# A change to a kernel

A Trainium2 kernel in Tile. Each change is traced through the code before it is run; then its result is given, and at the end why.

## The inputs

From the reference program:

~~~python
D_MODEL = 1024
BATCH = 1
SEQ = 256
DEPTH = 2
D_MIX = D_MODEL
D_FF = 2816
NSA_HEADS = 8
NSA_KV_GROUPS = 2
NSA_HEAD_DIM = 64
NSA_GROUP_SIZE = NSA_HEADS // NSA_KV_GROUPS
NSA_OUT = NSA_HEADS * NSA_HEAD_DIM
NSA_KV_DIM = NSA_KV_GROUPS * NSA_HEAD_DIM
CMP_BLOCK = 32
CMP_STRIDE = 16
SLC_BLOCK = 64
SLC_TOPK = 8
WINDOW = 512
Q_BLOCK = 128
POOL_WINDOWS = (2, 4, 8, 16)
POOL_GROUPS = 4
POOL_GROUP_DIM = 64
POOL_DIM = POOL_GROUPS * POOL_GROUP_DIM
GLA_HEADS = 4
GLA_KEY_DIM = 32
GLA_VAL_DIM = 64
GLA_GATE_RANK = 16
GLA_TAU = 16.0
GLA_CHUNK = 64
GLA_QK = GLA_HEADS * GLA_KEY_DIM
GLA_OUT = GLA_HEADS * GLA_VAL_DIM
IN_SPLITS = (NSA_OUT, NSA_KV_DIM, NSA_KV_DIM, NSA_KV_DIM, NSA_KV_DIM, NSA_KV_DIM, NSA_KV_DIM,
             3 * NSA_HEADS, POOL_DIM, GLA_QK, GLA_QK, GLA_OUT, GLA_GATE_RANK, GLA_OUT)
D_IN = NSA_OUT + 6 * NSA_KV_DIM + 3 * NSA_HEADS + POOL_DIM + 2 * GLA_QK + 2 * GLA_OUT + GLA_GATE_RANK
ALPHA = (2.0 * DEPTH) ** 0.25
LN_EPS = 1e-5
def setup_inputs(seed=0):
    out = dict(first_inputs(seed))
    for name, value in second_inputs(seed + 1).items():
        if name != "x":
            out[name + "_2"] = value
    return out
def setup_inputs(seed=0):
    import zlib
    import numpy as np
    out = dict(_drawn_inputs(seed))
    spreads = {}
    factors = {'gla_ba': 4.08, 'gla_norm_g': 3.192}
    for name, (base, spread) in spreads.items():
        noise = np.random.default_rng([zlib.crc32(name.encode()), seed]).standard_normal(out[name].shape)
        drawn = base * np.exp(spread * noise) if base else spread * noise
        out[name] = __import__('jax').numpy.asarray(drawn.astype(out[name].dtype))
    for name, factor in factors.items():
        out[name] = (out[name] * factor).astype(out[name].dtype)
    return out
~~~

## The kernel

This version passes the check below. Parts that the changes do not touch are left out, as marked.

~~~python
import math
from contextlib import contextmanager
import numpy as np
import concourse.bass as bass
import concourse.tile as tile
from concourse import mybir
from concourse._compat import with_exitstack
F32 = mybir.dt.float32
F32R = mybir.dt.float32r
BF16 = mybir.dt.bfloat16
I32 = mybir.dt.int32
AF = mybir.ActivationFunctionType
ALU = mybir.AluOpType
AX = mybir.AxisListType
PSUM = bass.MemoryType.PSUM
P = 128
T = 256
NT = 2
D = 1024
KD = D // P
HB = 512
ALPHA = 4.0 ** 0.25
LN_EPS = 1e-5
UNIT = 2048
# ... lines 25 to 30 left out
ROPE_THETA = np.float32(500000.0)
RMS_EPS = 1e-6
def host_consts():
    i = np.arange(P)
    tok = np.arange(T)
    parts = {"eye": np.eye(P)}
    parts["causal"] = np.where(i[None, :] <= i[:, None], 0.0, NEG)
    ends = 16 * np.arange(16) + 31
    cmpm = np.where((ends[None, :] <= tok[:, None]) & (np.arange(16)[None, :] < 15), 0.0, NEG)
    parts["cmpm"] = np.concatenate([np.tile(cmpm[t * P:(t + 1) * P], (1, 8)) for t in range(NT)], axis=1)
    reset = np.ones((P, T))
    reset[:, ::64] = 0.0
    parts["reset"] = reset
    parts["rsel"] = (i // 16 % 2 * 4 + i // 32)[:, None] == np.arange(8)[None, :]
    parts["hsel"] = i[:, None] // 32 == np.arange(4)[None, :]
    parts["glam"] = (i[:, None] // 64 == i[None, :] // 64) & (i[:, None] <= i[None, :])
    band = np.zeros((4, T, T))
# ... lines 48 to 50 left out
            band[g, t, t] -= 1.0
    bt = band.transpose(2, 0, 1)
    parts["band"] = np.stack([bt[:P, :, :P], bt[:P, :, P:], bt[P:, :, P:]], axis=1).reshape(P, -1)
    parts["after"] = np.concatenate([np.where(i[None, :] > i[:, None], 0.0, NEG),
                                     np.where(i[None, :] >= i[:, None], 0.0, NEG)], axis=1)
    sel = np.zeros((P, 8, P))
    for q in range(8):
        sel[q:24:8, q] = 1.0
    parts["sel"] = sel.reshape(P, -1)
    lev = []
    for z in LEVELS:
        lev.append((i[:, None] // z == i[None, :] // z) & (i[:, None] % z < z // 2) & (i[None, :] % z >= z // 2))
    parts["levels"] = np.concatenate(lev, axis=1)
    parts["b32"] = i[:, None] // 32 == np.arange(4)[None, :]
    parts["par"] = np.stack([i // 32 % 2 == 0, i // 32 % 2 == 1, i // 64 == 0, i // 64 == 1], axis=1)
    reset2 = np.ones((P, T))
    reset2[:, ::P] = 0.0
    parts["reset2"] = reset2
    sgn = np.ones((P, 1))
    sgn[8:16] = -1.0
    parts["sgn"] = sgn
    parts["last"] = np.tile(i[:, None] == P - 1, (1, P))
# ... lines 73 to 80 stand in the diff
        pos[k] = (at, v.shape[1])
        at += v.shape[1]
    return np.concatenate([v.astype(np.float32) for v in parts.values()], axis=1), pos
class Core:
    def __init__(self, ctx, tc, aps):
        self.tc, self.nc, self.a = tc, tc.nc, aps
        pool = lambda name, bufs, **k: ctx.enter_context(tc.tile_pool(name=name, bufs=bufs, **k))
        self.cp = pool("cp", 1)
        self.raw = pool("raw", 2)
        self.wp = pool("wp", 3)
        self.wx = None
        self.xp = pool("xp", 1)
        self.sp = pool("sp", 4)
        self.pm = pool("pm", 4, space=PSUM)
        self.turn = 0
        nc = self.nc
        self.pos = aps["pos"]
        self.eye = self.const("eye")
        with self.phase("init", 2):
            self.init()
    def init(self):
        nc = self.nc
        self.eyeb = self.cp.tile([P, P], BF16, name="eyeb")
        nc.vector.tensor_copy(self.eyeb, self.eye)
# ... lines 105 to 107 left out
        for t, k in ((self.causal, "causal"), (self.cmpm, "cmpm"), (self.glam, "glam")):
            nc.vector.tensor_copy(t, self.const(k, tmp=True))
        self.rsel = self.const("rsel")
        self.hsel = self.const("hsel")
        self.chunkm = self.cp.tile([P, P], BF16, name="chunkm")
        nc.vector.tensor_copy(self.chunkm, self.const("chunkm", tmp=True))
        self.after = self.cp.tile([P, 2 * P], BF16, name="after")
        nc.vector.tensor_copy(self.after, self.const("after", tmp=True))
        self.sel = self.cp.tile([24, 8, P], BF16, name="sel")
        nc.vector.tensor_copy(self.sel, self.const("sel", tmp=True)[:24].rearrange("p (q m) -> p q m", q=8))
        for k in ("b32", "par", "sgn", "last", "ones", "rope"):
            setattr(self, k, self.const(k))
    def const_ap(self, name):
        at, n = self.pos[name]
        return self.a["consts"][:, at:at + n]
    def const(self, name, tmp=False):
        at, n = self.pos[name]
# ... lines 125 to 128 left out
    def phase(self, name, t4=0, t2=0, t1=0, npy=4):
        with self.tc.tile_pool(name=name, bufs=1, reuse_waits="tile") as p, self.tc.tile_pool(name=name + "_ps", bufs=4, space=PSUM, reuse_waits="tile") as ps:
            old = getattr(self, "gp", None), getattr(self, "nt", None), getattr(self, "py", None), getattr(self, "npy", 4)
            self.gp, self.nt, self.py, self.npy = p, (t4, t2, t1), ps, npy
            yield p
            self.gp, self.nt, self.py, self.npy = old
    @contextmanager
    def more_weights(self, name):
        with self.tc.tile_pool(name=name, bufs=3, reuse_waits="tile") as p:
# ... lines 138 to 140 left out
    def t4(self, shape, name, dt=F32):
        return self.gp.tile(shape, dt, tag="t4", name=name, bufs=self.nt[0])
    def t2(self, shape, name, dt=F32):
        return self.gp.tile(shape, dt, tag="t2", name=name, bufs=self.nt[1])
    def t1(self, shape, name, dt=F32):
        return self.gp.tile(shape, dt, tag="t1", name=name, bufs=self.nt[2])
    def s(self, shape, name):
        return self.sp.tile(shape, F32, tag="s", name=name, bufs=36)
    def ps(self, name="pm", tag=None):
        if tag is None:
            self.turn = 1 - self.turn
            tag = ("ya", "yb")[self.turn]
        return self.pm.tile([P, HB], F32, tag=tag, name=name, bufs=2)
    def psy(self, name="py", tag="py"):
        return self.py.tile([P, HB], F32, tag=tag, name=name, bufs=self.npy if tag == "py" else 4 - self.npy)
    def unit(self, parts, shape, wp=None, soft=False):
# ... lines 157 to 160 left out
        hi = wp.tile([P, UNIT], F32R, name="whi")
        lo = wp.tile([P, UNIT], F32R, name="wlo")
# ... lines 163 to 176 left out
    def kunit(self, w, c0, n, soft=False):
        return self.unit([(ALL3, self.kcols(w, c0, n))], (KD, n), soft=soft)
    def runit(self, w, r0, nr, wp=None):
        return self.unit([(ALL3, w[r0:r0 + nr * P, :].rearrange("(a p) c -> p a c", p=P))], (nr, D), wp)
    def mm_b(self, out, w, x, c0, n=P):
        nc = self.nc
        (wh, wl), (xh, xl) = w, x
        for k in range(KD):
            for i, (a, b) in enumerate(((wh, xh), (wh, xl), (wl, xh))):
                nc.tensor.matmul(out, a[:, k, c0:c0 + n], b[:, k, :], start=(k == 0 and i == 0),
                                 stop=(k == KD - 1 and i == 2))
    def mm_a(self, out, x, t, w, c0, n):
        nc = self.nc
        (wh, wl), (xh, xl) = w, x
        ts = slice(t * P, (t + 1) * P)
        for k in range(KD):
            for i, (a, b) in enumerate(((xh, wh), (xh, wl), (xl, wh))):
                nc.tensor.matmul(out, a[:, k, ts], b[:, k, c0:c0 + n], start=(k == 0 and i == 0),
                                 stop=(k == KD - 1 and i == 2))
    def split(self, hi, lo, src):
        nc = self.nc
        nc.scalar.activation(hi, src, AF.Copy)
        nc.vector.tensor_tensor(lo, src, hi.bitcast(F32), op=ALU.subtract)
    def new_xT(self):
        return (self.xp.tile([P, KD, T], F32R, name="xTh"), self.xp.tile([P, KD, T], F32R, name="xTl"))
    def to_xT(self, xT, x, t):
        nc = self.nc
        for half in range(2):
            ps = self.psy()
            for j in range(4):
                k = 4 * half + j
                nc.tensor.transpose(ps[:, j * P:(j + 1) * P], x[:, k * P:(k + 1) * P], self.eye)
            s = slice(4 * half, 4 * half + 4)
            ts = slice(t * P, (t + 1) * P)
            self.split(xT[0][:, s, ts], xT[1][:, s, ts], ps.rearrange("p (k t) -> p k t", k=4))
    def rows(self, src, n, name):
        t = self.t4([P, n], name)
        self.nc.sync.dma_start(t, bass.AP(tensor=src.tensor, offset=src.offset, ap=[[0, P], [1, n]]))
        return t
    def rstd(self, var, eps, n=1, scale=1.0):
        nc = self.nc
        t = lambda name: self.s([P, n], name)
        v, y, h, e = t("rv"), t("ry"), t("rh"), t("re")
        nc.vector.tensor_scalar(v, var, scale, eps, op0=ALU.mult, op1=ALU.add)
        nc.vector.tensor_scalar(y.bitcast(I32), v.bitcast(I32), -0.5, float(0x5F3759DF), op0=ALU.mult, op1=ALU.add)
        nc.vector.tensor_scalar(h, v, -0.5, None, op0=ALU.mult)
        for _ in range(3):
            if n == 1:
                nc.vector.scalar_tensor_tensor(e, y, y, h, op0=ALU.mult, op1=ALU.mult)
            else:
                nc.vector.tensor_tensor(e, y, y, op=ALU.mult)
# ... lines 228 to 234 stand in the diff
        nc.vector.tensor_copy(b[:, 0], cols)
        nc.vector.tensor_tensor(d, cols, b[:, 0], op=ALU.subtract)
# ... lines 237 to 243 stand in the diff
        return r
    def ln(self, x, t, ys, coef, g, b):
        nc = self.nc
        v = self.gp.tile([P, D], F32, tag="nv", name="lnv", bufs=3)
        st = self.s([P, 2, 6], "st")
        nc.scalar.activation(v, x[:, t], AF.Copy, scale=ALPHA)
        for h in range(2):
            s = slice(h * HB, (h + 1) * HB)
            nc.vector.scalar_tensor_tensor(v[:, s], ys[t][h], coef, v[:, s], op0=ALU.mult, op1=ALU.add)
            nc.vector.bn_stats(st[:, h], v[:, s])
        mv = self.s([P, 2], "mv")
        nc.vector.bn_aggr(mv, st)
        nm = self.s([P, 1], "nm")
        nc.scalar.activation(nm, mv[:, 0:1], AF.Copy, scale=-1.0)
        for h in range(2):
            s = slice(h * HB, (h + 1) * HB)
            nc.scalar.activation(v[:, s], v[:, s], AF.Identity, bias=nm)
        r = self.rstd(mv[:, 1:2], LN_EPS)
        for h in range(2):
            s = slice(h * HB, (h + 1) * HB)
            nc.vector.scalar_tensor_tensor(v[:, s], v[:, s], r, g[:, s], op0=ALU.mult, op1=ALU.mult)
            nc.vector.tensor_tensor(x[:, t, s], v[:, s], b[:, s], op=ALU.add)
    def rms_out(self, x, t, ys, g):
        nc = self.nc
        sq = self.gp.tile([P, D], F32, tag="nv", name="sq", bufs=3)
        s2 = self.s([P, 2], "s2")
        for h in range(2):
            nc.scalar.activation(sq[:, h * HB:(h + 1) * HB], ys[t][h], AF.Square, accum_out=s2[:, h:h + 1])
        ss = self.s([P, 1], "ss")
        nc.vector.tensor_tensor(ss, s2[:, 0:1], s2[:, 1:2], op=ALU.add)
        r = self.rstd(ss, RMS_EPS, 1, 1.0 / D)
        for h in range(2):
            s = slice(h * HB, (h + 1) * HB)
            nc.vector.scalar_tensor_tensor(sq[:, s], ys[t][h], r, g[:, s], op0=ALU.mult, op1=ALU.mult)
            nc.vector.tensor_tensor(x[:, t, s], x[:, t, s], sq[:, s], op=ALU.add)
    def rms_in(self, x, t, g, xT):
        nc = self.nc
        sq = self.gp.tile([P, D], F32, tag="nv", name="sq", bufs=3)
        s2 = self.s([P, 2], "s2")
        for h in range(2):
            s = slice(h * HB, (h + 1) * HB)
# ... lines 285 to 292 left out
    def down_j(self, ys, h, w, j, t, first, last):
        nc = self.nc
        (hh, hl), (wh, wl) = h, w
        ts = slice(t * P, (t + 1) * P)
# ... lines 297 to 300 left out
    def downs(self, ys, units, first, last, tiles=(0, 1)):
# ... lines 302 to 312 left out
        ps = self.psy()
# ... lines 314 to 336 left out
    def products(self, u, xT, a, ps):
        if a:
            for t in range(NT):
                self.mm_a(ps[:, t * 256:(t + 1) * 256], xT, t, u, 0, 256)
        else:
            for j in range(2):
                self.mm_b(ps[:, j * T:(j + 1) * T], u, xT, j * P)
    def swiglu(self, xT, wg, wu, wd, F, post):
        nc = self.nc
        def up(c, a):
            pp = []
            for w in (wg, wu):
                u = self.kunit(w, c * 256, 256, soft=a)
                pp.append(self.ps(tag=("ya", "yb")[c % 2]) if a else self.psy())
# ... lines 351 to 360 left out
            ps = self.ps(tag=("ya", "yb")[c // 2 % 2]) if a else self.psy()
# ... lines 362 to 371 left out
def token_mix_in(c, xT, l, mp):
    nc, a = c.nc, c.a
    W = a["w_in"][l]
    oh, ol = new_mo(c)
    dma = nc.sync.dma_start
    def m(shape, name, bufs=1, dt=F32):
        return mp.tile(shape, dt, name=name, bufs=bufs)
    def bank(tag, bufs):
        return c.py.tile([P, HB], F32, tag=tag, name=tag, bufs=bufs)
    chain = lambda: bank("ch", 1)
    def by_tokens(u, name, eng, tag="ya"):
        ps = c.ps(tag=tag)
        c.products(u, xT, True, ps)
        o = m([P, NT, 256], name)
        p3 = ps.rearrange("p (t c) -> p t c", t=NT)
# ... lines 387 to 391 left out
    two = lambda c0, c1: [((slice(None), slice(None), slice(0, P)), c.kcols(W, c0, P)),
                          ((slice(None), slice(None), slice(P, 2 * P)), c.kcols(W, c1, P))]
# ... lines 394 to 398 left out
    per = m([32, P], "per")
# ... lines 400 to 412 left out
    ng = m([P, 256], "gng")
    dma(ng, bass.AP(tensor=a["gla_norm_g"].tensor, offset=a["gla_norm_g"].offset + l * 256, ap=[[0, P], [1, 256]]))
# ... lines 415 to 422 left out
    pm = c.ps(tag="ya")
# ... lines 424 to 431 left out
    nc.scalar.activation(ab, ab, AF.Exp, scale=-1.0)
    nc.scalar.activation(ab, ab, AF.Ln, bias=1.0)
# ... lines 434 to 443 left out
    nc.scalar.activation(eb, bc, AF.Exp, scale=1.0 / 16)
    nc.scalar.activation(en, bc, AF.Exp, scale=-1.0 / 16)
# ... lines 446 to 449 left out
    pg = chain()
# ... lines 451 to 456 left out
    pqk = c.ps(tag="ya")
# ... lines 458 to 461 left out
    pc = c.ps(tag="ya")
# ... lines 463 to 474 left out
    pk = c.ps(tag="ya")
# ... lines 476 to 478 left out
    qT = m([P, 4, T], "qT")
# ... lines 480 to 482 left out
        pq = c.ps(tag="ya")
# ... lines 484 to 496 left out
    pk = chain()
# ... lines 498 to 513 left out
    for t in range(NT):
        ts = slice(t * P, (t + 1) * P)
        pa = chain()
        nc.tensor.matmul(pa, kt[:, ts], qbd[:, t].rearrange("p h i -> p (h i)"), start=True, stop=True)
        at = m([P, 4, P], "at")
        nc.gpsimd.memset(at, 0.0)
        nc.vector.copy_predicated(at, c.glam[:, None, :].to_broadcast([P, 4, P]), pa.rearrange("p (h i) -> p h i", h=4))
        po = chain()
# ... lines 522 to 529 left out
    def compress():
        pp = chain()
        nc.tensor.transpose(pp[:, :32], per, c.eye[:32, :32])
        nc.vector.tensor_copy(Z[:, :, 2, 0:32:2], pp[:, :32].rearrange("p (i j) -> p i j", i=2))
        for i in range(2):
# ... lines 535 to 537 left out
            pb = c.s([64, 1], "pb")
# ... lines 539 to 544 left out
            if i == 0:
                for g in range(2):
                    rows = slice(g * 64, g * 64 + 64)
                    nc.tensor.matmul(p2[rows, :16], w2[i], gh[:, 0, g, :], start=True, stop=True)
                for g in range(2):
                    rows = slice(g * 64, g * 64 + 64)
# ... lines 551 to 559 left out
        p3 = po.rearrange("p (h d) -> p h d", h=8)
# ... lines 561 to 564 left out
    def attend(br, t):
        k, v = ksw[:, br - 1], vsw[:, :, (br - 1) * P:br * P]
        L = (t + 1) * P
        nh = 512 // L
        ts = slice(t * P, (t + 1) * P)
        den = c.s([P, 8], "den")
        po = c.ps(tag="yb")
        units = [(r0, g) for r0 in range(0, 4, nh) for g in range(2)]
        for i, (r0, g) in enumerate(units):
            rows = slice(g * 64, g * 64 + 64)
            sc = bank("sc", 2)
            for j in range(nh):
                nc.tensor.matmul(sc[:, j * L:(j + 1) * L], qT[rows, r0 + j, ts], k[rows, :L], start=True, stop=False)
                nc.tensor.matmul(sc[:, j * L + t * P:(j + 1) * L], c.eyeb, c.causal, start=False, stop=True)
            nm = c.s([P, 4], "nm")
            nc.vector.tensor_reduce(nm[:, :nh], sc.rearrange("p (h s) -> p h s", h=nh), axis=AX.X, op=ALU.max,
                                    negate=True)
            p = m([P, HB], "p", 3)
            for j in range(nh):
                h = g * 4 + r0 + j
                nc.scalar.activation(p[:, j * L:(j + 1) * L], sc[:, j * L:(j + 1) * L], AF.Exp, bias=nm[:, j:j + 1],
                                     accum_out=den[:, h:h + 1])
            yield
            pt = bank("pt", 1)
            for s in range(t + 1):
                for j in range(nh):
                    nc.tensor.transpose(pt[:, (s * nh + j) * P:(s * nh + j + 1) * P],
                                        p[:, j * L + s * P:j * L + (s + 1) * P], c.eye)
            pT = m([P, HB], "pT", 3)
            if g:
                nc.vector.tensor_copy(pT, pt)
            else:
                nc.scalar.activation(pT, pt, AF.Copy)
            for j in range(nh):
                h = g * 4 + r0 + j
                for s in range(t + 1):
                    nc.tensor.matmul(po[:, h * 64:h * 64 + 64], pT[:, (s * nh + j) * P:(s * nh + j + 1) * P], v[:, s, rows],
                                     start=(s == 0), stop=(s == t))
        combine(br, t, den, po, br == 2, False)
        yield
    def compressed(t):
        ts = slice(t * P, (t + 1) * P)
        sc = bank("sc", 2)
# ... lines 608 to 611 left out
        nm = c.s([P, 8], "nmc")
        nc.vector.tensor_reduce(nm, s3, axis=AX.X, op=ALU.max)
# ... lines 614 to 617 left out
        den = c.s([P, 8], "denc")
# ... lines 619 to 621 left out
        nc.vector.tensor_scalar(gd, den, 0.0, None, op0=ALU.is_equal)
        nc.vector.tensor_tensor(den, den, gd, op=ALU.add)
        yield
        pt = bank("pt", 1)
# ... lines 626 to 628 left out
        po = c.ps(tag="yb")
        nc.tensor.matmul(po, pcT, vblk.rearrange("p h d -> p (h d)"), start=True, stop=True)
        combine(0, t, den, po, False, True)
        pt = bank("pt", 1)
# ... lines 633 to 644 left out
    def gla_gate():
        pr = c.ps(tag="ya")
# ... lines 647 to 656 left out
        pt = chain()
# ... lines 658 to 661 left out
        pp = chain()
# ... lines 663 to 672 left out
        py = chain()
# ... lines 674 to 683 left out
def out_proj(c, o, units, post):
    ys = []
    oh, ol = o
# ... lines 687 to 693 left out
def bcast(c, src, n, name, off=0):
    t = c.t4([P, n], name) if n > 256 else c.t1([P, n], name)
    c.nc.sync.dma_start(t, bass.AP(tensor=src.tensor, offset=src.offset + off, ap=[[0, P], [1, n]]))
    return t
def log1pexp(c, out, ab, n):
    c.nc.scalar.activation(out, ab, AF.Exp, scale=-1.0)
    c.nc.scalar.activation(out, out, AF.Ln, bias=1.0)
# ... lines 701 to 703 left out
def gdn_in(c, xT, j, mp):
    nc, a = c.nc, c.a
    W = a["gdn_w_in_2"][j]
    oh, ol = new_mo(c)
    dma = nc.sync.dma_start
    def m(shape, name, bufs=1, dt=F32):
        return mp.tile(shape, dt, name=name, bufs=bufs)
# ... lines 711 to 714 left out
    ng = m([P, P], "ng")
    dma(ng, bass.AP(tensor=a["gdn_norm_g_2"].tensor, offset=a["gdn_norm_g_2"].offset + j * P, ap=[[0, P], [1, P]]))
# ... lines 717 to 722 left out
    bias = c.s([16, 1], "bias")
# ... lines 724 to 731 left out
    pg = c.ps()
    c.mm_b(pg[:16, :T], ug, xT, 0, 16)
    gx = m([16, T], "ks")
    l1 = m([16, T], "vn")
# ... lines 736 to 738 left out
    nc.vector.scalar_tensor_tensor(gx, gx, 0.0, l1, op0=ALU.max, op1=ALU.add)
    nc.vector.tensor_scalar(gx, gx, coef, None, op0=ALU.mult)
    nc.vector.tensor_tensor_scan(gx[:8], reset2, gx[:8], 0.0, op0=ALU.mult, op1=ALU.add)
    pg = c.psy()
# ... lines 743 to 756 left out
        ps = c.ps()
# ... lines 758 to 767 left out
    def project(f):
        kq = m([P, 2, 4, T], "kq", 2)
        vT = m([P, 4, T], "vT", 2)
        for i, b0 in ((0, 8), (1, 0)):
            for r in range(2):
                conv_silu(b0 + 4 * f + 2 * r, kq[:, i, 2 * r:2 * r + 2])
        for r in range(2):
            conv_silu(16 + 4 * f + 2 * r, vT[:, 2 * r:2 * r + 2])
        return kq, vT
    def inverse(f, kq):
        hs = slice(4 * f, 4 * f + 4)
        pn = c.psy()
        for i in range(2):
            for h in range(4):
                if h % 2 == 0:
                    sq = m([P, 2, T], "sq")
# ... lines 784 to 791 left out
        row = m([P, 2, 8], "row", 2)
# ... lines 793 to 804 left out
        E = m([P, 8, 2, P], "E", 2)
        rows = [c.rows_of(row[:, i]) for i in range(2)]
        for h in range(4):
            pb = c.psy()
            pk = c.psy()
            for t in range(NT):
                q = h * 2 + t
                ts = slice(t * P, (t + 1) * P)
# ... lines 813 to 817 left out
                nc.scalar.activation(E[:, q], pb[:, t * 256:(t + 1) * 256].rearrange("p (i s) -> p i s", i=2), AF.Exp,
                                     bias=cj[:, q:q + 1])
# ... lines 820 to 823 left out
        both = (0, 1)
        def level(z):
            def one(g):
# ... lines 827 to 888 left out
    def values(f, kq, vT, xi, E, ex, kst):
# ... lines 890 to 901 left out
        pk = c.psy()
# ... lines 903 to 932 left out
        nc.vector.tensor_tensor(o1[:, :, 1, :], o1[:, :, 1, :], p1, op=ALU.add)
        o8 = o1.rearrange("p h t v -> p (h t) v")
        s8 = c.s([P, 8], "s8")
        for r in range(2):
            osq = m([P, 4, P], "sq")
            nc.scalar.activation(osq, o8[:, 4 * r:4 * r + 4], AF.Square)
            nc.vector.tensor_reduce(s8[:, 4 * r:4 * r + 4], osq, axis=AX.X, op=ALU.add)
        r = c.rstd(s8, RMS_EPS, 8, 1.0 / P)
        nc.vector.tensor_tensor(o8, o8, r[:, :, None].to_broadcast([P, 8, P]), op=ALU.mult)
        return o1
    def gates(f):
        zs = []
        for p in (2 * f, 2 * f + 1):
            u = c.kunit(W, 3072 + 256 * p, 256)
            ps = c.ps()
            for t in range(NT):
                c.mm_a(ps[:, t * 256:(t + 1) * 256], xT, t, u, 0, 256)
            z = m([P, 4, P], "z", 2)
            nc.scalar.activation(z, mats(ps, 4), AF.Silu)
            nc.gpsimd.tensor_tensor(z, z, ng[:, None, :].to_broadcast([P, 4, P]), op=ALU.mult)
            zs.append(z.rearrange("p (t h) v -> p h t v", t=2))
        return zs
    def finish(f, o1, zs):
        for r in range(2):
            pt = c.psy()
            for h in range(2):
                nc.vector.tensor_tensor(o1[:, 2 * r + h], o1[:, 2 * r + h], zs[r][:, h], op=ALU.mult)
                for t in range(NT):
                    q = h * 2 + t
                    nc.tensor.transpose(pt[:, q * P:(q + 1) * P], o1[:, 2 * r + h, t, :], c.eye)
            b = slice(4 * f + 2 * r, 4 * f + 2 * r + 2)
            c.split(oh[:, b, :], ol[:, b, :], pt.rearrange("p (h t) -> p h t", h=2))
    kq0 = project(0)
    i0 = inverse(0, kq0[0])
    kq1 = project(1)
    z0 = gates(0)
    i1 = inverse(1, kq1[0])
    finish(0, values(0, *kq0, *i0), z0)
    z1 = gates(1)
    o1 = values(1, *kq1, *i1)
# ... lines 973 to 1215 stand in the diff
    second = [k for i in range(4) for k in ((("gdn", "mlstm", "diff")[i % 3], i, i // 3), ("mlp", i, 0))]
    return first + second
@with_exitstack
def tile_two_blocks(ctx, tc, aps, out, first=0, last=99):
    nc = tc.nc
    c = Core(ctx, tc, aps)
    x = c.cp.tile([P, NT, D], F32, name="x")
    for t in range(NT):
        nc.sync.dma_start(x[:, t], aps["x"][0, t * P:(t + 1) * P, :])
    subs = list(enumerate(sublayers(aps)))[first:last]
    ng2 = aps["norm_g_2"]
    def gains(n):
        r = []
        if n < 6:
            r = [c.rows(aps[k][n // 3, n % 3], D, k) for k in ("ln_g", "ln_b")]
        else:
            r = [c.rows(ng2[(n - 6) // 2, 2 * (n % 2) + 1], D, "g1")]
        if n + 1 >= 6 and n + 1 < 14:
            r.append(c.rows(ng2[(n - 5) // 2, 2 * ((n + 1) % 2)], D, "g0"))
        return r
    def ender(n, g, xT):
        def post(t, ys):
# ... lines 1238 to 1243 left out
            elif n + 1 < 6:
# ... lines 1245 to 1248 left out
    xT = c.new_xT()
    with c.phase("first", 2):
        for t in range(NT):
            if first < 6:
                c.to_xT(xT, x[:, t], t)
            else:
                c.rms_in(x, t, c.rows(ng2[(first - 6) // 2, 2 * (first % 2)], D, "g0"), xT)
    for n, (kind, l, j) in subs:
        o = None
        if kind == "mix":
            o = token_mix(c, xT, l)
            W = aps["w_out"][l]
            units = [(b, (lambda b=b: c.runit(W, b * P, 2))) for b in (4, 6, 0, 2)]
        elif kind in ("gdn", "mlstm", "diff"):
            if kind == "diff":
                o, W = diff(c, xT, j, 0.8 - 0.6 * math.exp(-0.3 * l)), aps["diff_w_out_2"][j]
            else:
                o, W = (gdn if kind == "gdn" else mlstm)(c, xT, j), aps[kind + "_w_out_2"][j]
# ... lines 1267 to 1283 left out
def kernel(**inputs):
# ... lines 1285 to 1289 left out
    for name in _INS + ["consts"]:
        v = np.ascontiguousarray(inputs[name] if name in inputs else consts)
        arrays[f"in_{name}_dram"] = v
        aps[name] = nc.dram_tensor(f"in_{name}_dram", v.shape, mybir.dt.from_np(v.dtype), kind="ExternalInput").ap()
# ... lines 1294 to 1298 left out
~~~

## The check

Each version is built for the chip and then run in the instruction-level simulator with its race detector on. The run must end, and the outputs must be finite and agree with the reference within bounds. A version can fail by a data race, a semaphore race, a deadlock, NaN or inf, wrong values, a read of memory that it has not written, or a refusal by the build. The simulator fills memory that was never written with NaN and refuses most reads of bytes that still belong to an earlier tile. Tile gives a tile its slot at its first write; tiles of one tag take their slots in the order in which the code first writes them, while other ready work may be reordered; a deadlock over slots is found when the kernel is built.

## Change 1, to the kernel above

~~~diff
--- before.py
+++ after.py
@@ -73,8 +73,8 @@
     parts["ones"] = np.ones((P, P))
     inv = ROPE_THETA ** (-np.arange(0, 16, 2, dtype=np.float32) / np.float32(16))
     ang = tok.astype(np.float32)[:, None] * inv[None, :].astype(np.float32)
-    cs = np.stack([np.cos(ang), np.sin(ang)], axis=1)
-    parts["rope"] = cs.reshape(NT, P, 16).transpose(1, 0, 2).reshape(P, 32)
+    cs = np.stack([np.cos(ang), np.cos(ang), -np.sin(ang), np.sin(ang)], axis=1)
+    parts["rope"] = cs.reshape(NT, P, 32).transpose(1, 0, 2).reshape(P, 64)
     parts["chunkm"] = np.where(i[None, :] // 64 <= i[:, None] // 64, 0.0, NEG)
     at, pos = 0, {}
     for k, v in parts.items():
@@ -228,7 +228,7 @@
                 nc.vector.tensor_tensor(e, e, h, op=ALU.mult)
             nc.vector.scalar_tensor_tensor(y, e, 1.5, y, op0=ALU.add, op1=ALU.mult)
         return y
-    def rows_of(self, cols):
+    def rows_of(self, cols, tag="py"):
         nc = self.nc
         b = self.sp.tile([P, 3, 8], BF16, tag="s", name="parts", bufs=36)
         d = self.s([P, 8], "rest")
@@ -237,7 +237,7 @@
         nc.vector.tensor_copy(b[:, 1], d)
         nc.vector.tensor_tensor(d, d, b[:, 1], op=ALU.subtract)
         nc.vector.tensor_copy(b[:, 2], d)
-        ps = self.py.tile([24, P], BF16, tag="py", name="pr", bufs=self.npy)
+        ps = self.py.tile([24, P], BF16, tag=tag, name="pr", bufs=self.npy if tag == "py" else 1)
         nc.tensor.transpose(ps, b.rearrange("p a q -> p (a q)"), self.eyeb)
         r = self.sp.tile([24, P], BF16, name="rows", bufs=4)
         nc.vector.tensor_copy(r, ps)
@@ -973,243 +973,288 @@
     finish(1, o1, z1)
     return oh, ol
 def mlstm(c, xT, j):
-    with c.phase(f"mlstm{j}", 4, 10, 16):
-        return mlstm_in(c, xT, j)
-def mlstm_in(c, xT, j):
+    with c.phase(f"mlstm{j}") as mp:
+        return mlstm_in(c, xT, j, mp)
+def mlstm_in(c, xT, j, mp):
     nc, a = c.nc, c.a
     W = a["mlstm_w_in_2"][j]
     oh, ol = new_mo(c)
     dma = nc.sync.dma_start
+    def m(shape, name, bufs=1, dt=F32):
+        return mp.tile(shape, dt, name=name, bufs=bufs)
+    def bank(tag, bufs):
+        return c.py.tile([P, HB], F32, tag=tag, name=tag, bufs=bufs)
+    va = m([P, NT, 8, 132], "va")
+    nc.gpsimd.memset(va[:, :, :, 128:129], 1.0)
+    ng = m([P, D], "ngm")
+    def vals(p, soft=False, tag="ya"):
+        ps = c.ps(tag=tag)
+        c.products(c.kunit(W, 1024 + 256 * p, 256, soft=soft), xT, True, ps)
+        nc.scalar.activation(va[:, :, 2 * p:2 * p + 2, :P], ps.rearrange("p (t h v) -> p t h v", t=2, h=2), AF.Copy)
+    def ogate(p, soft=False):
+        ps = c.ps(tag="ya")
+        c.products(c.kunit(W, 2048 + 256 * p, 256, soft=soft), xT, True, ps)
+        z = m([P, NT, 2, P], "z", 4)
+        nc.scalar.activation(z, ps.rearrange("p (t h v) -> p t h v", t=2, h=2), AF.Sigmoid)
+        nc.gpsimd.tensor_tensor(z, z, ng[:, None, p * 256:(p + 1) * 256].rearrange("p o (h v) -> p o h v", h=2)
+                                .to_broadcast([P, NT, 2, P]), op=ALU.mult)
+        return z
+    def quad(p):
+        qk = m([P, 2, 2, T], "qk", 2)
+        for i in range(2):
+            ps = c.ps(tag="ya")
+            c.products(c.kunit(W, i * 512 + p * 256, 256), xT, False, ps)
+            nc.scalar.activation(qk[:, i], ps.rearrange("p (b t) -> p b t", b=2), AF.Copy)
+        return qk
+    vals(0, True)
+    vals(1, True)
+    vals(2, True, "yb")
     gb = c.s([40, 1], "gb")
     nc.vector.memset(gb, 0.0)
     gsrc = a["mlstm_gate_b_2"][j]
     for r, q in ((0, 0), (32, 1)):
         dma(gb[r:r + 8], gsrc[q].rearrange("(p o) -> p o", o=1))
+    dma(ng, bass.AP(tensor=a["mlstm_norm_g_2"].tensor, offset=a["mlstm_norm_g_2"].offset + j * D, ap=[[0, P], [1, D]]))
     nc.vector.tensor_scalar(gb, gb, 1.0 / 15, None, op0=ALU.mult)
     all2 = (slice(None), slice(None))
     um = c.unit([(all2 + (slice(0, 8),), c.kcols(W, 3072, 8)), (all2 + (slice(8, 32),), c.kcols(W, 0, 24)),
                  (all2 + (slice(32, 40),), c.kcols(W, 3080, 8))], (KD, 40))
-    pm = c.ps()
+    pm = c.ps(tag="ya")
     c.mm_b(pm[:40, :T], um, xT, 0, 40)
-    th = c.t1([40, T], "th")
+    th = m([40, T], "th")
     nc.scalar.activation(th, pm[:40, :T], AF.Tanh, bias=gb, scale=1.0 / 15)
-    fr = c.t1([8, T], "fr")
+    fr = m([8, T], "fr")
     nc.vector.tensor_scalar(fr, th[32:40], 15.0, None, op0=ALU.mult)
-    ir = c.t1([8, T], "ir")
+    ir = m([8, T], "ir")
     nc.vector.tensor_scalar(ir, th[:8], 15.0, None, op0=ALU.mult)
-    l1 = c.t1([8, T], "l1")
+    l1 = m([8, T], "l1")
     nc.scalar.activation(l1, fr, AF.Abs)
     log1pexp(c, l1, l1, 8)
     nc.vector.scalar_tensor_tensor(fr, fr, 0.0, l1, op0=ALU.min, op1=ALU.subtract)
-    F = c.t1([8, T], "F")
-    one = c.t1([8, T], "one")
+    F = m([8, T], "F")
+    one = m([8, T], "one")
     nc.vector.memset(one, 1.0)
     nc.vector.tensor_tensor_scan(F, one, fr, 0.0, op0=ALU.mult, op1=ALU.add)
-    ga = c.t4([8, 3, T], "ga")
+    ga = m([8, 3, T], "ga")
     nc.vector.tensor_tensor(ga[:, 0], ir, F, op=ALU.subtract)
     nc.vector.tensor_tensor_scan(ga[:, 1], ga[:, 0], ga[:, 0], 0.0, op0=ALU.max, op1=ALU.max)
     nc.vector.scalar_tensor_tensor(ga[:, 2], ga[:, 1], -1.0, F, op0=ALU.mult, op1=ALU.subtract)
     nc.vector.tensor_scalar(ga[:, 1], ga[:, 1], -1.0, None, op0=ALU.mult)
-    pg = c.ps()
+    pg = bank("tr", 1)
     for t in range(NT):
         for q in range(3):
             o = (t * 3 + q) * 8
             nc.tensor.transpose(pg[:, o:o + 8], ga[:, q, t * P:(t + 1) * P], c.eye[:8, :8])
-    gc = c.t1([P, NT, 3, 8], "gc")
+    gc = m([P, NT, 3, 8], "gc")
     nc.vector.tensor_copy(gc, pg[:, :48].rearrange("p (t q h) -> p t q h", t=NT, q=3))
-    em = c.s([P, NT, 8], "em")
-    nc.scalar.activation(em, gc[:, :, 2, :], AF.Exp)
-    ng = bcast(c, a["mlstm_norm_g_2"], D, "ngm", j * D)
-    mrows = [c.rows_of(gc[:, t, 1, :]) for t in range(NT)]
-    va = c.gp.tile([P, NT, 8, 132], F32, name="va")
-    nc.gpsimd.memset(va[:, :, :, 128:129], 1.0)
-    def quad(p):
-        qk = c.t4([P, 2, 2, T], "qk")
-        for i in range(2):
-            u = c.kunit(W, i * 512 + p * 256, 256)
-            ps = c.ps()
-            for b in range(2):
-                c.mm_b(ps[:, b * T:(b + 1) * T], u, xT, b * P)
-            nc.scalar.activation(qk[:, i], ps.rearrange("p (b t) -> p b t", b=2), AF.Copy)
-        return qk
-    def vals(p):
-        u = c.kunit(W, 1024 + 256 * p, 256)
-        ps = c.ps()
-        for t in range(NT):
-            c.mm_a(ps[:, t * 256:(t + 1) * 256], xT, t, u, 0, 256)
-        for t in range(NT):
-            nc.scalar.activation(va[:, t, 2 * p:2 * p + 2, :P], ps[:, t * 256:(t + 1) * 256].rearrange("p (h v) -> p h v", h=2),
-                                 AF.Copy)
-    def ogate(p):
-        u = c.kunit(W, 2048 + 256 * p, 256)
-        ps = c.ps()
-        for t in range(NT):
-            c.mm_a(ps[:, t * 256:(t + 1) * 256], xT, t, u, 0, 256)
-        z = c.t2([P, NT, 2, P], "z")
-        nc.scalar.activation(z, ps.rearrange("p (t h v) -> p t h v", t=2, h=2), AF.Sigmoid)
-        for t in range(NT):
-            nc.gpsimd.tensor_tensor(z[:, t], z[:, t], ng[:, p * 256:(p + 1) * 256].rearrange("p (h v) -> p h v", h=2),
-                                    op=ALU.mult)
-        return z
-    def head(h, qk):
+    em = m([P, 8, NT], "em")
+    nc.scalar.activation(em.rearrange("p h t -> p t h"), gc[:, :, 2, :], AF.Exp)
+    mrows = [c.rows_of(gc[:, t, 1, :], "tr") for t in range(NT)]
+    def scores(h, qk):
         b, rows = (h % 4) // 2, slice((h % 2) * 64, (h % 2) * 64 + 64)
-        pb = c.ps()
+        pb = bank("pb", 2)
         for i, (o, t) in enumerate(((0, 0), (2, 1), (1, 1))):
             d = pb[:, o * P:(o + 1) * P]
             if i < 2:
                 nc.tensor.matmul(d, c.eyeb, c.after[:, P:], start=True, stop=False)
             nc.tensor.matmul(d, c.sel[:, h, :], mrows[t], start=(i == 2), stop=True)
-        E = c.t2([P, 3, P], "E")
+        E = m([P, 3, P], "E", 2)
         nc.scalar.activation(E[:, 0:2], pb[:, :T].rearrange("p (t s) -> p t s", t=2), AF.Exp, bias=gc[:, 0, 0, h:h + 1])
         nc.scalar.activation(E[:, 2], pb[:, T:T + P], AF.Exp, bias=gc[:, 1, 0, h:h + 1])
-        pk = c.ps()
+        pk = bank("pk", 1)
         nc.tensor.matmul(pk[:, :T], qk[rows, 1, b, 0:P], qk[rows, 0, b, :], start=True, stop=True)
         nc.tensor.matmul(pk[:, T:T + P], qk[rows, 1, b, P:T], qk[rows, 0, b, P:T], start=True, stop=True)
-        st = c.t2([P, 3, P], "st")
+        st = m([P, 3, P], "st", 2)
         nc.vector.scalar_tensor_tensor(st, pk[:, :T + P].rearrange("p (s t) -> p s t", s=3), 0.125, E, op0=ALU.mult,
                                        op1=ALU.mult)
-        pn = c.ps()
+        return st
+    def weigh(h, st):
+        pn = c.ps(tag="yb")
         nc.tensor.matmul(pn[:, :129], st[:, 0], va[:, 0, h, :129], start=True, stop=True)
         nc.tensor.matmul(pn[:, 256:385], st[:, 1], va[:, 0, h, :129], start=True, stop=False)
         nc.tensor.matmul(pn[:, 256:385], st[:, 2], va[:, 1, h, :129], start=False, stop=True)
-        n3 = pn.rearrange("p (t c) -> p t c", t=2)
-        return n3
-    def norm(h, n3, z, on):
-        den = c.s([P, 2], "den")
-        nc.vector.tensor_scalar(den[:, :, None], n3[:, :, 128:129], -1.0, None, op0=ALU.mult)
-        nc.vector.tensor_tensor(den[:, :, None], den[:, :, None], n3[:, :, 128:129], op=ALU.max)
-        nc.vector.tensor_tensor(den, den, em[:, :, h], op=ALU.max)
+        return pn.rearrange("p (t c) -> p t c", t=2)
+    def norm(p, pns, z):
+        den = c.s([P, 2, 2], "den")
+        for i in range(2):
+            nc.vector.tensor_copy(den[:, i, :, None], pns[i][:, :, 128:129])
+        neg = c.s([P, 2, 2], "neg")
+        nc.vector.tensor_scalar(neg, den, -1.0, None, op0=ALU.mult)
+        nc.vector.tensor_tensor(den, den, neg, op=ALU.max)
+        nc.vector.tensor_tensor(den, den, em[:, 2 * p:2 * p + 2], op=ALU.max)
         nc.vector.reciprocal(den, den)
-        ho = c.t1([P, 2, P], "ho")
-        nc.vector.tensor_tensor(ho, n3[:, :, :P], den[:, :, None].to_broadcast([P, 2, P]), op=ALU.mult)
-        sq = c.t1([P, 2, P], "sqm")
+        ho = m([P, 4, P], "ho", 2)
+        for i in range(2):
+            nc.vector.tensor_tensor(ho[:, 2 * i:2 * i + 2], pns[i][:, :, :P], den[:, i, :, None].to_broadcast([P, 2, P]),
+                                    op=ALU.mult)
+        sq = m([P, 4, P], "sqm", 2)
         nc.scalar.activation(sq, ho, AF.Square)
-        s2 = c.s([P, 2], "s2m")
-        nc.vector.tensor_reduce(s2, sq, axis=AX.X, op=ALU.add)
-        r = c.rstd(s2, RMS_EPS, 2, 1.0 / P)
-        nc.vector.tensor_tensor(ho, ho, r[:, :, None].to_broadcast([P, 2, P]), op=ALU.mult)
-        nc.vector.tensor_tensor(on, ho, z[:, :, h % 2, :], op=ALU.mult)
-    qk = None
-    for p in range(4):
-        if p % 2 == 0:
-            qk = quad(p // 2)
-        vals(p)
-        z = ogate(p)
-        pt = c.ps()
-        for h in (2 * p, 2 * p + 1):
-            n3 = head(h, qk)
-            on = c.t1([P, 2, P], "onm")
-            norm(h, n3, z, on)
-            for t in range(NT):
-                m = (h % 2) * 2 + t
-                nc.tensor.transpose(pt[:, m * P:(m + 1) * P], on[:, t, :], c.eye)
+        s4 = c.s([P, 4], "s4m")
+        nc.vector.tensor_reduce(s4, sq, axis=AX.X, op=ALU.add)
+        r = c.rstd(s4, RMS_EPS, 4, 1.0 / P)
+        nc.vector.tensor_tensor(ho, ho, r[:, :, None].to_broadcast([P, 4, P]), op=ALU.mult)
+        nc.vector.tensor_tensor(ho.rearrange("p (h t) v -> p h t v", h=2), ho.rearrange("p (h t) v -> p h t v", h=2),
+                                z.rearrange("p t h v -> p h t v"), op=ALU.mult)
+        pt = bank("tr", 1)
+        for i in range(4):
+            nc.tensor.transpose(pt[:, i * P:(i + 1) * P], ho[:, i, :], c.eye)
         c.split(oh[:, 2 * p:2 * p + 2, :], ol[:, 2 * p:2 * p + 2, :], pt.rearrange("p (h t) -> p h t", h=2))
+    qk, z, st, pns = {}, {}, {}, {}
+    qk[0] = quad(0)
+    z[0] = ogate(0)
+    for h in range(9):
+        if h < 8:
+            st[h] = scores(h, qk[h // 4])
+        if h:
+            pns[h - 1] = weigh(h - 1, st[h - 1])
+        if h and h % 2 == 0:
+            norm(h // 2 - 1, (pns[h - 2], pns[h - 1]), z[h // 2 - 1])
+        if h == 0:
+            z[1] = ogate(1)
+        elif h == 1:
+            qk[1] = quad(1)
+        elif h == 2:
+            z[2] = ogate(2)
+            vals(3)
+        elif h == 4:
+            z[3] = ogate(3)
     return oh, ol
 def diff(c, xT, j, lambda_init):
-    with c.phase(f"diff{j}", 2, 16, 8):
-        return diff_in(c, xT, j, lambda_init)
-def diff_in(c, xT, j, lambda_init):
+    with c.phase(f"diff{j}") as mp:
+        return diff_in(c, xT, j, lambda_init, mp)
+def diff_in(c, xT, j, lambda_init, mp):
     nc, a = c.nc, c.a
     W = a["diff_w_in_2"][j]
     oh, ol = new_mo(c)
-    lp = bcast(c, a["diff_lambda_2"], 256, "lp", j * 256)
-    pr = c.t1([P, 2, 64], "pr")
+    def m(shape, name, bufs=1, dt=F32):
+        return mp.tile(shape, dt, name=name, bufs=bufs)
+    def bank(tag, bufs):
+        return c.py.tile([P, HB], F32, tag=tag, name=tag, bufs=bufs)
+    def turned(u, name, scale):
+        ps = c.ps(tag="ya")
+        c.products(u, xT, True, ps)
+        q = m([P, NT, 4, 64], name, 2)
+        nc.scalar.activation(q, ps.rearrange("p (t m d) -> p t m d", t=2, m=4), AF.Copy, scale=scale)
+        w = m([P, 2, NT, 4, 16], name + "w", 2)
+        tab = lambda i, s: c.rope.rearrange("p (t i d) -> p t i d", t=NT, i=2)[:, :, i, None, s].to_broadcast(
+            [P, NT, 4, s.stop - s.start])
+        lo, hi, both = slice(0, 8), slice(8, 16), slice(0, 16)
+        nc.gpsimd.tensor_tensor(w[:, 0], q[:, :, :, both], tab(0, both), op=ALU.mult)
+        nc.gpsimd.tensor_tensor(w[:, 1, :, :, lo], q[:, :, :, hi], tab(1, lo), op=ALU.mult)
+        nc.gpsimd.tensor_tensor(w[:, 1, :, :, hi], q[:, :, :, lo], tab(1, hi), op=ALU.mult)
+        nc.gpsimd.tensor_tensor(q[:, :, :, both], w[:, 0], w[:, 1], op=ALU.add)
+        pt = bank("tr", 1)
+        for h in range(2):
+            for t in range(NT):
+                i = h * 2 + t
+                nc.tensor.transpose(pt[:, i * P:(i + 1) * P], q[:, t, 2 * h:2 * h + 2, :].rearrange("p c d -> p (c d)"), c.eye)
+        o = m([P, 2, T], name + "T", 3)
+        nc.scalar.activation(o, pt.rearrange("p (h t) -> p h t", h=2), AF.Copy)
+        return o
+    def project(p, soft=False):
+        kT = turned(c.kunit(W, 1024 + 256 * p, 256, soft=soft), "dk", 1.0)
+        qT = turned(c.kunit(W, 256 * p, 256, soft=soft), "dq", 0.125)
+        ps = c.ps(tag="yb" if soft else "ya")
+        c.products(c.kunit(W, 2048 + 256 * p, 256, soft=soft), xT, True, ps)
+        v = m([P, NT, 2, P], "dv", 3)
+        nc.vector.tensor_copy(v, ps.rearrange("p (t h d) -> p t h d", t=2, h=2))
+        return qT, kT, v
+    first = project(0, True)
+    lp = m([P, 256], "lp")
+    nc.sync.dma_start(lp, bass.AP(tensor=a["diff_lambda_2"].tensor, offset=a["diff_lambda_2"].offset + j * 256,
+                                  ap=[[0, P], [1, 256]]))
+    ng = m([P, P], "ngd")
+    nc.sync.dma_start(ng, bass.AP(tensor=a["diff_norm_g_2"].tensor, offset=a["diff_norm_g_2"].offset + j * P,
+                                  ap=[[0, P], [1, P]]))
+    pr = m([P, 2, 64], "pr")
     l4 = lp.rearrange("p (a b d) -> p a b d", a=2, b=2)
     nc.vector.tensor_tensor(pr, l4[:, :, 0, :], l4[:, :, 1, :], op=ALU.mult)
     ls = c.s([P, 2], "ls")
     nc.vector.tensor_reduce(ls, pr, axis=AX.X, op=ALU.add)
     nc.scalar.activation(ls, ls, AF.Exp)
-    nlam = c.s([P, 1], "nlam")
+    nlam = m([P, 1], "nlam")
     nc.vector.scalar_tensor_tensor(nlam, ls[:, 0:1], lambda_init, ls[:, 1:2], op0=ALU.add, op1=ALU.subtract)
     nc.vector.tensor_scalar(nlam, nlam, -1.0, None, op0=ALU.mult)
-    ng = bcast(c, a["diff_norm_g_2"], P, "ngd", j * P)
-    ngs = c.t1([P, P], "ngs")
+    ngs = m([P, P], "ngs")
     nc.vector.tensor_scalar(ngs, ng, 1.0 - lambda_init, None, op0=ALU.mult)
-    def rope_T(u, name, scale):
-        ps = c.ps()
-        for t in range(NT):
-            c.mm_a(ps[:, t * 256:(t + 1) * 256], xT, t, u, 0, 256)
-        q = c.t2([P, NT, 4, 64], name)
-        nc.scalar.activation(q, ps.rearrange("p (t m d) -> p t m d", t=2, m=4), AF.Copy, scale=scale)
-        tmp = c.t1([P, 4, NT * 32], "tmp")
-        for t in range(NT):
-            cs = [c.rope[:, t * 16 + i * 8:t * 16 + i * 8 + 8][:, None, :].to_broadcast([P, 4, 8]) for i in range(2)]
-            x1, x2 = q[:, t, :, 0:8], q[:, t, :, 8:16]
-            w = [tmp[:, i, t * 32:(t + 1) * 32].rearrange("p (m d) -> p m d", m=4) for i in range(4)]
-            nc.vector.tensor_tensor(w[0], x1, cs[0], op=ALU.mult)
-            nc.vector.tensor_tensor(w[1], x2, cs[1], op=ALU.mult)
-            nc.vector.tensor_tensor(w[2], x1, cs[1], op=ALU.mult)
-            nc.vector.tensor_tensor(w[3], x2, cs[0], op=ALU.mult)
-            nc.vector.tensor_tensor(x1, w[0], w[1], op=ALU.subtract)
-            nc.vector.tensor_tensor(x2, w[2], w[3], op=ALU.add)
-        pt = c.ps()
-        for h in range(2):
-            for t in range(NT):
-                m = h * 2 + t
-                nc.tensor.transpose(pt[:, m * P:(m + 1) * P], q[:, t, 2 * h:2 * h + 2, :].rearrange("p c d -> p (c d)"), c.eye)
-        o = c.t2([P, 2, T], name + "T")
-        nc.scalar.activation(o, pt.rearrange("p (h t) -> p h t", h=2), AF.Copy)
-        return o
-    for p in range(4):
-        qT = rope_T(c.kunit(W, 256 * p, 256), "dq", 0.125)
-        kT = rope_T(c.kunit(W, 1024 + 256 * p, 256), "dk", 1.0)
-        u = c.kunit(W, 2048 + 256 * p, 256)
-        ps = c.ps()
-        for t in range(NT):
-            c.mm_a(ps[:, t * 256:(t + 1) * 256], xT, t, u, 0, 256)
-        v = c.t2([P, NT, 2, P], "dv")
-        nc.vector.tensor_copy(v, ps.rearrange("p (t h d) -> p t h d", t=2, h=2))
-        o = c.t2([P, 2, 2, P], "do")
-        po = c.ps()
-        for t in range(NT):
+    def weights(qT, kT, t, den):
+        L = (t + 1) * P
+        ts = slice(t * P, (t + 1) * P)
+        es = []
+        for ch in range(2):
+            rows = slice(ch * 64, ch * 64 + 64)
+            sc = bank("sc", 2)
+            for h in range(2):
+                nc.tensor.matmul(sc[:, h * L:(h + 1) * L], qT[rows, h, ts], kT[rows, h, :L], start=True, stop=False)
+                nc.tensor.matmul(sc[:, h * L + t * P:(h + 1) * L], c.eyeb, c.chunkm, start=False, stop=True)
+            nm = c.s([P, 2], "dnm")
+            nc.vector.tensor_reduce(nm, sc[:, :2 * L].rearrange("p (h s) -> p h s", h=2), axis=AX.X, op=ALU.max, negate=True)
+            e = m([P, 2, L], "de", 5)
+            for h in range(2):
+                nc.scalar.activation(e[:, h], sc[:, h * L:(h + 1) * L], AF.Exp, bias=nm[:, h:h + 1],
+                                     accum_out=den[:, t, ch, h:h + 1])
+                es.append(e[:, h])
+        return es
+    def attend(p, qT, kT, v):
+        den = m([P, NT, 2, 2], "dden", 3)
+        rec = m([P, NT, 2, 2], "drec", 3)
+        po = c.ps(tag="yb")
+        es = {}
+        for t in range(NT + 1):
+            if t < NT:
+                es[t] = weights(qT, kT, t, den)
+            if t == 0:
+                continue
+            t = t - 1
             L = (t + 1) * P
-            ts = slice(t * P, (t + 1) * P)
-            pp = []
-            nm = c.s([P, 2, 2], "dnm")
-            den = c.s([P, 2, 2], "dden")
-            for ch in range(2):
-                rows = slice(ch * 64, ch * 64 + 64)
-                sc = c.ps()
-                for h in range(2):
-                    nc.tensor.matmul(sc[:, h * L:(h + 1) * L], qT[rows, h, ts], kT[rows, h, :L], start=True, stop=False)
-                    nc.tensor.matmul(sc[:, h * L + t * P:(h + 1) * L], c.eyeb, c.chunkm, start=False, stop=True)
-                nc.vector.tensor_reduce(nm[:, ch], sc[:, :2 * L].rearrange("p (h s) -> p h s", h=2), axis=AX.X, op=ALU.max,
-                                        negate=True)
-                e = c.t2([P, 2, L], "de")
-                for h in range(2):
-                    nc.scalar.activation(e[:, h], sc[:, h * L:(h + 1) * L], AF.Exp, bias=nm[:, ch, h:h + 1],
-                                         accum_out=den[:, ch, h:h + 1])
-                pp.append(e)
-            nc.vector.reciprocal(den, den)
-            nc.vector.tensor_scalar(den[:, 1], den[:, 1], nlam, None, op0=ALU.mult)
+            nc.vector.reciprocal(rec[:, t], den[:, t])
+            fac = c.s([P, 2], "fac")
+            nc.vector.scalar_tensor_tensor(fac, den[:, t, 0], nlam, rec[:, t, 1], op0=ALU.mult, op1=ALU.mult)
             for h in range(2):
-                nc.vector.tensor_scalar(pp[0][:, h], pp[0][:, h], den[:, 0, h:h + 1], None, op0=ALU.mult)
-                nc.vector.scalar_tensor_tensor(pp[0][:, h], pp[1][:, h], den[:, 1, h:h + 1], pp[0][:, h], op0=ALU.mult,
-                                               op1=ALU.add)
-            pt = c.ps()
+                nc.vector.scalar_tensor_tensor(es[t][h], es[t][2 + h], fac[:, h:h + 1], es[t][h], op0=ALU.mult, op1=ALU.add)
+            pt = bank("pt", 1)
             for h in range(2):
                 for s in range(t + 1):
-                    m = h * (t + 1) + s
-                    nc.tensor.transpose(pt[:, m * P:(m + 1) * P], pp[0][:, h, s * P:(s + 1) * P], c.eye)
-            pT = c.t2([P, 2, L], "dpT")
+                    i = h * (t + 1) + s
+                    nc.tensor.transpose(pt[:, i * P:(i + 1) * P], es[t][h][:, s * P:(s + 1) * P], c.eye)
+            pT = m([P, 2, L], "dpT", 3)
             nc.scalar.activation(pT, pt[:, :2 * L].rearrange("p (h s) -> p h s", h=2), AF.Copy)
             for h in range(2):
+                i = t * 2 + h
                 for s in range(t + 1):
-                    nc.tensor.matmul(po[:, (h * 2 + t) * P:(h * 2 + t + 1) * P], pT[:, h, s * P:(s + 1) * P], v[:, s, h, :],
-                                     start=(s == 0), stop=(s == t))
-        p3 = po.rearrange("p (m v) -> p m v", m=4)
-        sq = c.t2([P, 4, P], "dsq")
-        nc.scalar.activation(sq, p3, AF.Square)
-        s4 = c.s([P, 4], "ds4")
-        nc.vector.tensor_reduce(s4, sq, axis=AX.X, op=ALU.add)
-        r = c.rstd(s4, RMS_EPS, 4, 1.0 / P)
-        o4 = o.rearrange("p h t v -> p (h t) v")
-        nc.vector.tensor_tensor(o4, p3, r[:, :, None].to_broadcast([P, 4, P]), op=ALU.mult)
-        nc.vector.tensor_tensor(o4, o4, ngs[:, None, :].to_broadcast([P, 4, P]), op=ALU.mult)
-        pt = c.ps()
-        for m in range(4):
-            nc.tensor.transpose(pt[:, m * P:(m + 1) * P], o4[:, m, :], c.eye)
-        c.split(oh[:, 2 * p:2 * p + 2, :], ol[:, 2 * p:2 * p + 2, :], pt.rearrange("p (h t) -> p h t", h=2))
+                    nc.tensor.matmul(po[:, i * P:(i + 1) * P], pT[:, h, s * P:(s + 1) * P], v[:, s, h, :], start=(s == 0),
+                                     stop=(s == t))
+            if p == 3 or t:
+                finish(p, po, rec, (t,) if p == 3 else (0, 1))
+    def finish(p, po, rec, tiles):
+        n = 2 * len(tiles)
+        t0 = tiles[0]
+        p3 = po[:, t0 * 2 * P:(t0 * 2 + n) * P].rearrange("p (m v) -> p m v", m=n)
+        sq = m([P, 4, P], "dsq", 2)
+        nc.scalar.activation(sq[:, :n], p3, AF.Square)
+        s4 = c.s([P, 4], "ds4")[:, :n]
+        nc.vector.tensor_reduce(s4, sq[:, :n], axis=AX.X, op=ALU.add)
+        r0 = c.s([P, 4], "dr0")[:, :n]
+        nc.vector.tensor_copy(r0.rearrange("p (t h) -> p t h", h=2), rec[:, t0:t0 + n // 2, 0, :])
+        nc.vector.tensor_tensor(s4, s4, r0, op=ALU.mult)
+        nc.vector.tensor_tensor(s4, s4, r0, op=ALU.mult)
+        r = c.rstd(s4, RMS_EPS, n, 1.0 / P)
+        nc.vector.tensor_tensor(r, r, r0, op=ALU.mult)
+        o = m([P, 4, P], "do", 2)
+        for i in range(n):
+            nc.vector.scalar_tensor_tensor(o[:, i], p3[:, i], r[:, i:i + 1], ngs, op0=ALU.mult, op1=ALU.mult)
+        pt = bank("tr", 1)
+        k = n // 2
+        for t in range(k):
+            for h in range(2):
+                nc.tensor.transpose(pt[:, (h * k + t) * P:(h * k + t + 1) * P], o[:, t * 2 + h, :], c.eye)
+        b, ts = slice(2 * p, 2 * p + 2), slice(t0 * P, (t0 + k) * P)
+        c.split(oh[:, b, ts], ol[:, b, ts], pt[:, :n * P].rearrange("p (h t) -> p h t", h=2))
+    pr = [first, project(1)]
+    for p in range(4):
+        attend(p, *pr[p])
+        if p + 2 < 4:
+            pr.append(project(p + 2))
     return oh, ol
 def sublayers(aps):
     first = [("ffn", l, 0) if s == 0 else ("ffn", l, 1) if s == 2 else ("mix", l, 0) for l in range(2) for s in range(3)]
~~~

### Trace

1. The diff in order.
   - The `rope` constant goes from 32 to 64 columns.
   - `rows_of` takes a PSUM tag.
   - `mlstm` gets its own pool `mp`, with PSUM tags `tr`(1), `pb`(2), `pk`(1) and explicit `ya`/`yb`. Heads are pipelined over `for h in range(9)`, and `norm` handles two heads.
   - `diff` gets `mp` and tags `tr`(1), `sc`(2), `pt`(1). Rope moves to GpSimd, the 1/den factor moves into `finish`, and projections run ahead.

2. Rope table. `cs` is `[T,4,8]` = cos, cos, -sin, sin. It is reshaped to `(NT,P,32)` and then to `[P,64]`. The view `"p (t i d)"` with t=2, i=2 has d=16, so `tab(0, both)` is cos,cos, `tab(1, lo)` is -sin and `tab(1, hi)` is sin.
   - lo becomes x1·cos − x2·sin and hi becomes x2·cos + x1·sin, as the removed six lines gave.
   - All three products read `q` before the final add overwrites `q[..., both]`. That is a WAR on one engine, tracked by tile history, and each GpSimd lane stays on its own partition.
   - Every operand is in SBUF. Patterns have at most three free dims (strides 256, 64, 1 for `q`; 32, 0, 1 for the table).
   - The only printed readers of `c.rope` are in `diff`. Offsets in `pos` come from `v.shape[1]`, so later constants move with it. The growth is 128 B per partition.

3. PSUM banks. `pm` holds `ya` 2 + `yb` 2. `mlstm` adds 1+2+1 and `diff` adds 1+2+1, giving 8 of 8 in each. Does anything still open tag `py`? `products` uses the tile passed to it, and `rows_of(..., "tr")` takes `bufs=1`. No `psy` call remains in either function. The `[24,P]` bf16 tile fits the 2 KiB bank.

4. `mlstm` order before the loop. `vals(0..2)` fill heads 0–5 of `va`, and the memset fills column 128. Columns 129–131 stay unwritten, but `weigh` reads only `:129`. `ng` is DMA'd after the `vals` calls and before `ogate(0)`, its first reader. `pg` in `tr` is freed by the copy to `gc`; the two `pr` tiles then take `tr` in turn, each freed by its copy to `r`. `mrows` uses 2 of 4 `rows` slots.

5. Loop by hand.
   - h=0: `scores(0)`, `ogate(1)`.
   - h=1: `scores(1)`, `weigh(0)` into yb, `quad(1)`.
   - h=2: `scores(2)` needs the `st` slot of head 0, whose reader `weigh(0)` precedes it. Then `weigh(1)`, `norm(0)`, `ogate(2)`, `vals(3)`.
   - h=4: `scores(4)` uses `qk[1]`, made at h=1. `norm(1)` uses `z[1]`, and `z[3]` is made.
   - h=7: `weigh(6)` reads va heads 6,7, written at h=2.
   - h=8: `scores` is skipped; `weigh(7)`, `norm(3)`.
   - Does `yb` block? `weigh(2)` at h=3 needs head 0's bank, and `norm(0)` at h=2 is its last reader. No wait points at later-written code. `z` holds 4 slots for 4 tiles.

6. `norm` values. `den[:, i, :, None]` is `[P,2,1]`, matching `pns[i][:, :, 128:129]`. The negated copy and max give |n|. `em` is `[P,8,NT]`, written through `"p h t -> p t h"` from `gc[:, :, 2, :]`, so `em[:, 2p:2p+2]` is (head, tile) like `den`. `ho` index is h·2+t, and `z` is permuted to h,t. The transposes land at i=h·2+t, and `split` reads `"p (h t)"`. Each Vector op takes at most one PSUM input, which the Trainium skill's PSUM page requires. `den` is copied out first.

7. In `scores`, each column range of `pb` starts with its own `start`: ranges 0 and 2 accumulate two matmuls back to back, and range 1 is a single matmul. The PSUM page says a start clears bits for the whole bank and leaves data, and no group is open across another start. Closed.

8. `diff` slots. Order is project 0, project 1, attend 0, project 2, attend 1, project 3, attend 2, attend 3. `dkT`, `dqT` and `dv` have 3 slots; project 3 needs those of pair 0, whose readers are in attend 0, earlier. `de` has 5: attend 0 writes four, and attend 1's second tile needs the slot of one of attend 0's tiles, all read before. Within an attend, `weights(1)` precedes the use of `es[0]` with four tiles live, so five suffice. `sc` needs two and each is read before the next round. `po` alternates on `yb`.

9. `diff` algebra. `fac` = den0·nlam·(1/den1); `es[t][h]` becomes e0 + fac·e1, which is den0 times the old combined weight. List indices `h` and `2+h` are ch 0 and ch 1. `finish` multiplies the square sum by r0 twice, adds eps in `rstd`, then multiplies r by r0: the old normalisation. `po` block i=t·2+h matches `rec[:, t, 0, h]` through `"p (t h)"`. Transposes go to h·k+t, and `split` reads `(h t)` with h=2.
   - Loop trips: trip 0 only writes `es[0]`; trip 1 writes `es[1]` and handles t=0; trip 2 handles t=1. All four `den` entries of a t are written before `reciprocal`.

10. p=3: is `po` read while PE writes it? `finish(3, ..., (0,))` reads columns 0–255, then t=1 matmuls write 256–511 of the same bank, with starts. Tile serialises same-bank pairs of two engines, and the starts leave columns 0–255's data alone. With n=2 only `o[:, 0:2]` and `sq[:, :2]` are written, and only those are read. `ts` covers one 128-token half each time, so both halves of `oh` are filled.

11. Space and names. The new `mlstm` pool is near 52 KiB against about 61 KiB before. `diff` is near 57 KiB against about 42 KiB, still under the 61 KiB that a sibling phase held in the passing code. `nlam`, `em` and `ngs` move from rotating tags to single-buffer names. The removed loop variable `m` does not shadow the new function `m`. The reuse of `pr` as a list follows the tile's last read.

12. The riskiest new access is the split `finish` for p=3, reading half of a bank that PE writes next; Tile's bank tracking closes it. Next is the 1/den refactor, closed by the two multiplications by `r0` and the final `r` times `r0`. The hidden `unit(..., soft)` and `new_mo` lines are not decisive here. No fault was found, so the forecast is a pass.

Verdict before the run: it passes the check (chance of passing: 87 in 100).

### Result

The version passed the check.

## Why change 1 passed

A near version failed with a data race:

~~~text
PsumBankConflict: PSUM bank conflict (core 0): PE WRITE(sc_17523) and the earlier PE WRITE(sc_17523) both use PSUM bank 5, partitions 0-31, and nothing orders them: the earlier instruction is PE instruction #12018 and engine PE is only synchronized with PE instructions through #11962. PSUM collision: two Tensor Engine matmuls from different row tiles (stationary operands at SBUF partitions 0 and 64, tiling mode 64x128) write the same PSUM bank quadrant (partitions 0-127 and 0-127) without ordering. The PE array runs different row tiles of one tiling mode concurrently; on trn2 this is NRT error 1004 (PSUM_COLLISION) at 4 or more fp32 columns per matmul and silently wrong sums at 1-2 columns.
[cut]
~~~

From that version to this one:

~~~diff
--- before.py
+++ after.py
@@ -1182,21 +1182,17 @@
         ts = slice(t * P, (t + 1) * P)
         es = []
-        nb = 512 // L // 2
-        for c0 in range(0, 2, nb):
+        for ch in range(2):
+            rows = slice(ch * 64, ch * 64 + 64)
             sc = bank("sc", 2)
-            for i in range(2 * nb):
-                ch, h = c0 + i // 2, i % 2
-                rows = slice(ch * 64, ch * 64 + 64)
-                nc.tensor.matmul(sc[:, i * L:(i + 1) * L], qT[rows, h, ts], kT[rows, h, :L], start=True, stop=False)
-                nc.tensor.matmul(sc[:, i * L + t * P:(i + 1) * L], c.eyeb, c.chunkm, start=False, stop=True)
-            nm = c.s([P, 4], "dnm")
-            nc.vector.tensor_reduce(nm[:, :2 * nb], sc.rearrange("p (h s) -> p h s", h=2 * nb), axis=AX.X, op=ALU.max,
-                                    negate=True)
-            e = m([P, HB], "de", 5)
-            for i in range(2 * nb):
-                ch, h = c0 + i // 2, i % 2
-                nc.scalar.activation(e[:, i * L:(i + 1) * L], sc[:, i * L:(i + 1) * L], AF.Exp, bias=nm[:, i:i + 1],
+            for h in range(2):
+                nc.tensor.matmul(sc[:, h * L:(h + 1) * L], qT[rows, h, ts], kT[rows, h, :L], start=True, stop=False)
+                nc.tensor.matmul(sc[:, h * L + t * P:(h + 1) * L], c.eyeb, c.chunkm, start=False, stop=True)
+            nm = c.s([P, 2], "dnm")
+            nc.vector.tensor_reduce(nm, sc[:, :2 * L].rearrange("p (h s) -> p h s", h=2), axis=AX.X, op=ALU.max, negate=True)
+            e = m([P, 2, L], "de", 5)
+            for h in range(2):
+                nc.scalar.activation(e[:, h], sc[:, h * L:(h + 1) * L], AF.Exp, bias=nm[:, h:h + 1],
                                      accum_out=den[:, t, ch, h:h + 1])
-                es.append(e[:, i * L:(i + 1) * L])
+                es.append(e[:, h])
         return es
     def attend(p, qT, kT, v):
~~~

The place most likely to break is `weights` in `diff`. Its score matmuls read `qT[rows, h, ts]` with `rows = slice(ch * 64, ch * 64 + 64)`, so ch 0 and ch 1 are two row tiles of the PE array. The PSUM page says different row tiles may not write one bank at the same time, and Tile gives two TensorE instructions in one bank queue order only, which does not suffice across row tiles.

What keeps it right is `for ch in range(2):` with `sc = bank("sc", 2)` inside it. Each `sc` tile receives scores from one row tile only, plus the full-height `c.eyeb` matmuls. When a slot is reused, its next writer waits for the earlier tile's readers, which themselves waited for that tile's matmuls.

The near version had `nb = 512 // L // 2`. At t=0, L=128 gives nb=2, so one `sc` took i=0..3 with `ch = c0 + i // 2`, both channels. At t=1 nb is 1 and the channels were apart. Its message names two PE writes of `sc_17523`, stationary operands at partitions 0 and 64, mode 64x128. In `weights` only a ch 0 and a ch 1 score matmul at t=0 fit that. The `c.eyeb` matmuls between them did not count as ordering.

On a chip. No chip run of this version is shown, and a pass in the simulator leaves that open.

The trace in hindsight. The forecast was right, but no step examined row tiles. Step 3 counted banks, step 7 the start flags of `pb`, and step 10 relied on tracking between two engines, which does not cover PE against PE. Step 8's "`sc` needs two" counted slots without asking which partitions feed each bank. Step 5 says that `weigh(6)` reads va heads 6 and 7; it reads head 6 only, and `weigh(7)` at h=8 reads head 7, which leaves the order argument standing.

Step 11: "`diff` is near 57 KiB against about 42 KiB": the old t2 and t1 slots are 16 × 2048 + 8 × 1024 = 40,960 B, 40 KiB. "about 61 KiB before" for `mlstm`: 61,696 B, 60.25 KiB.

The result settles the doubts about space, the rope table, slot order and the 1/den refactor. Step 12's remark on `unit` and `new_mo` rested on left-out lines.

To carry over. When matmuls with 64-row operands are packed into PSUM banks, list the start partition of each stationary operand per bank: two row tiles of one tiling mode that write the same bank quadrant without ordering collide, and queue order under Tile does not separate them.
